# A change to a kernel

A Trainium2 kernel in raw Bass. Each change is traced through the code before it is run; then its result is given, and at the end why.

## The inputs

From the reference program:

~~~python
D_MODEL = 1024
BATCH = 1
SEQ = 512
DEPTH = 2
CHUNK = 64
N_META = 16
N_A = DEPTH // 2
N_B = DEPTH - N_A
D_FF = 2816
POOL_WINDOWS = (2, 4, 8, 16)
N_POOL_GROUPS = len(POOL_WINDOWS)
POOL_GROUP = D_MODEL // N_POOL_GROUPS
N_HEADS = 8
QK_NOPE = 64
QK_ROPE = 32
V_HEAD = 64
KV_RANK = 256
Q_RANK = 384
ROPE_THETA = 10000.0
Q_BLOCK = 128
EPS = 1e-6
DEPTH_2 = 1
HEAD_DIM = 64
W_ATTN = N_HEADS * HEAD_DIM
C_CONF = D_MODEL // 2
CONF_WIDTH = 31
C_SC = D_MODEL // 2
SC_WIDTH = 3
N_BRANCH = 3
D_FF_2 = ((8 * D_MODEL + 2) // 3 + 255) // 256 * 256
BLOCK_Q = 128
SPLIT_SIZES = (W_ATTN, W_ATTN, W_ATTN, C_CONF, C_CONF, C_SC, C_SC, C_SC, N_BRANCH * D_MODEL)
SPLIT_IDX = tuple(int(i) for i in np.cumsum(SPLIT_SIZES)[:-1])
N_IN = int(sum(SPLIT_SIZES))
_drawn_inputs = setup_inputs
def setup_inputs(seed=0):
    out = dict(first_inputs(seed))
    for name, value in second_inputs(seed + 1).items():
        if name != "x":
            out[name + "_2"] = value
    return out
def setup_inputs(seed=0):
    import zlib
    import numpy as np
    out = dict(_drawn_inputs(seed))
    spreads = {}
    factors = {'kv_in_norm': 3.573,
     'kv_latent_norm': 3.584,
     'q_latent_norm': 4.994,
     'q_norm_g_2': 7.58,
     'k_norm_g_2': 7.648,
     'conf_dw_b_2': 5.107,
     'conf_ln_g_2': 3.375,
     'conf_ln_b_2': 8.0,
     'gate_b_2': 8.0}
    for name, (base, spread) in spreads.items():
        noise = np.random.default_rng([zlib.crc32(name.encode()), seed]).standard_normal(out[name].shape)
        drawn = base * np.exp(spread * noise) if base else spread * noise
        out[name] = __import__('jax').numpy.asarray(drawn.astype(out[name].dtype))
    for name, factor in factors.items():
        out[name] = (out[name] * factor).astype(out[name].dtype)
    return out
~~~

## The kernel

This version passes the check below. Parts that the changes do not touch are left out, as marked.

~~~python
from contextlib import ExitStack
import numpy as np
import concourse.bass as bass
from concourse import mybir
F32 = mybir.dt.float32
F32R = mybir.dt.float32r
ALU = mybir.AluOpType
ACT = mybir.ActivationFunctionType
AX_X = mybir.AxisListType.X
P = 128
D = 1024
KD = D // P
# ... lines 13 to 20 left out
KP = KD // 2
# ... lines 22 to 36 left out
SLOTS = 4
BANK = 512
# ... lines 39 to 47 left out
for _n, _k in (("ffn1_norm", 16), ("mix_norm", 16), ("ffn2_norm", 16), ("pool_scale", 8),
# ... lines 49 to 52 left out
    GAIN[_n] = sum(n for _, n in GAIN.values()), _k
NGAIN = sum(n for _, n in GAIN.values())
# ... lines 55 to 137 left out
USERS = [[] for _ in LOADS]
# ... lines 139 to 172 left out
    after = {"z": 3, "r": 1, "o": 1}
# ... lines 174 to 180 left out
def program(nc, w, out, C):
    C.start()
    at = C.at
    ctx = ExitStack()
    with ctx:
        def sem(name):
            return ctx.enter_context(nc.semaphore(name))
# ... lines 188 to 307 left out
        ztok = [slice(a, a + P) for a in (max(0, min(t - POOL_W[-1], T1 - P)) for t, _ in zout)]
# ... lines 309 to 318 left out
        ps = ctx.enter_context(nc.psum_tensor("ps", [P, 2 * SLOTS, BANK], F32))
# ... lines 320 to 327 left out
        def slot(name, T):
            s = C.slot.get(name, 0)
            return ps[:, 2 * s:2 * s + 2, 0:HALF] if T == T1 else ps[:, 2 * s, 0:T]
        def like(ap, T):
            return pairs(ap) if T == T1 else ap
        def halves(s, T):
            return ps[:, 2 * s:2 * s + 2, 0:T // 2]
        def flat(s):
            return ps[:, 2 * s:2 * s + 2, :].rearrange("p c n -> p (c n)")
# ... lines 337 to 348 left out
        pe_done = sem("pe_done")
# ... lines 350 to 371 left out
        def _(sp):
# ... lines 373 to 462 left out
        def _(pool):
# ... lines 464 to 496 left out
        def _(pe):
# ... lines 498 to 516 left out
            def product(s, T, wcol, sl, rhs, start, stop):
# ... lines 518 to 520 left out
                for n, (lhs, r) in enumerate(((wh, aH_), (wh, aL_), (wl, aH_))):
                    for c, (a, b) in enumerate(parts):
                        ins = nc.tensor.matmul(ps[:, 2 * s + c, 0:b - a], lhs, r[:, a:b],
                                               start=start and n == 0, stop=stop and n == 2,
                                               skip_group_check=True)
# ... lines 526 to 534 left out
            def stats(name, s, src, lhs, ev):
                pe.wait_ge(dve_done, at("dve", ev))
                for n, ap in enumerate(src):
                    T = ap.shape[1]
                    cuts = [(0, HALF), (HALF, T1)] if T == T1 else [(0, T)]
                    for c, (a, b) in enumerate(cuts):
                        ins = nc.tensor.matmul(ps[:, 2 * s + c, 0:b - a], lhs, ap[:, a:b],
                                               start=n == 0, stop=n == len(src) - 1,
                                               skip_group_check=True)
# ... lines 544 to 552 left out
                borrow(f"f{f}", ftok(f), s, f"ss:f{f}:{KD - 1}")
            def first_iteration(f):
                T = ftok(f)
                TH = T // 2
                bH, bL = blocks[f]
                st = f"gu{f}0"
                slots = {"g": (3, 1), "u": (2, 0)}
                runs = [("g1", None), ("g2", None)]
                if f < 2:
                    runs += [("u1", 0), ("u2", 0), ("u1", 1), ("u2", 1)]
                else:
                    runs += [("u1", None), ("u2", None)]
                for p, only in runs:
                    i, what, e = PLAIN.index(p), p[0], int(p[1]) - 1
                    b = XI[(1, 2)[e]]
                    if only == 1:
                        if p == "u1":
                            ffn_stats(f, 0)
                    else:
                        weights(U0[st] + i)
                    for j, k in ([(j, k) for k in range(KP) for j in range(2)] if p == "g1" else
                                 [(j, k) for j in range(2) for k in range(KP) if only in (None, j)]):
                        if e == 0 and k == 0:
                            group(f"{st}:0:{what}{j}", ("dve", f"rd:{st}:0:{what}{j}"), slots[what][j])
                        if what == "g" and j == 0:
                            pe.wait_ge(dve_done, at("dve", f"xp:f{f}:{4 * e + k}"))
                        s = slots[what][j]
                        c = k * 2 * P + j * P
                        wh, wl = (t[:, (U0[st] + i) % RING, c:c + P] for t in (wH, wL))
                        for q, (lhs, x) in enumerate(((wh, bH), (wh, bL), (wl, bH))):
                            for half in range(2):
                                ins = nc.tensor.matmul(ps[:, 2 * s + half, 0:TH], lhs, x[:, b + half, k, :],
                                                       start=e == k == q == 0,
                                                       stop=e == 1 and k == KP - 1 and q == 2,
                                                       skip_group_check=True)
                        if k == KP - 1 and (e or j):
                            done(ins, f"{st}:0:{p}.{j}")
                    if p == "g1" and f > 2:
                        ffn_stats(f, 0)
            def ffn(f):
                T = ftok(f)
                TH = T // 2
                bH, bL = blocks[f]
                aH, aL = hidden[f]
                turn = 0
                for part, n in enumerate(PAIRS):
                    st = f"gu{f}{part}"
                    for it in range(n):
                        u = first_unit(f, part, it)
                        x, y, z = (0, 3)[turn % 2], 1, 2
                        turn += 1
                        if part == it == 0:
                            first_iteration(f)
                            continue
                        for i, p in enumerate(turns(part, it)):
                            weights(u + i)
                            if p == 1:
                                s = group(f"{st}:{it}:x", ("dve", f"rd:{st}:{it}:x"), x)
                            elif p == 5:
                                s = group(f"{st}:{it}:y", ("dve", f"rd:{st}:{it}:y"), y)
                            elif p == 2:
                                s = group(f"{st}:{it}:z", ("dve", f"rd:{st}:{it}:z"), z)
                            elif p == 6:
                                s = x
                                pe.wait_ge(act_done, at("act", f"{st}:{it}:c1"))
                            elif p == 3:
                                s = y
                                pe.wait_ge(act_done, at("act", f"{st}:{it}:c5"))
                            elif p == 7:
                                s = x
                                pe.wait_ge(act_done, at("act", f"{st}:{it}:c6"))
                            else:
                                s = x
                            for j in range(2):
                                if p == 4:
                                    pe.wait_ge(dve_done, at("dve", f"{st}:{it}:u22{j}"))
                                for k in range(KP):
                                    if part == 0 and it == 1 and j == 0 and p in (4, 5, 6, 7):
                                        pe.wait_ge(dve_done, at("dve", f"x{p}:f{f}:{k}"))
                                    c = k * 2 * P + j * P
# ... lines 633 to 642 stand in the diff
                    st = f"dn{f}{part}"
                    u = U0[st]
                    order = (3 - x, 1, 2, x)
                    for dg in range(2):
                        sl = []
                        for js in down_steps(n, dg, part):
                            for j in js:
                                weights(u + dg * n + j)
                            for d in range(4):
                                if js[0] == 0:
                                    sl.append(group(f"{st}:{4 * dg + d}", None, order[d]))
                                for fl in range(2 * js[0], 2 * js[-1] + 2):
                                    j, e = fl // 2, fl % 2
                                    if dg == 0 and d == 0 and e == 0:
                                        pe.wait_ge(dve_done, at("dve", f"gu{f}{part}:{j}:lo"))
                                    ins = product(sl[d], T, e * 512 + d * P, (u + dg * n + j) % RING,
                                                  (aH[:, fl, :], aL[:, fl, :]),
                                                  fl == 0, fl == 2 * n - 1)
                                if js[-1] == n - 1:
                                    done(ins, f"{st}:{4 * dg + d}")
                            if js[-1] < n - 1:
                                done(ins, f"{st}:u{dg * n + js[-1]}")
                count[0] = 0
            def transposed(dst, src, n):
                return nc.tensor.transpose(dst, src, ident[0:n, 0:n])
            ffn(0)
            for j in range(2):
                weights(U0["pool"] + j)
            sl = {}
            def maps(t, gs):
                if t not in sl:
                    sl[t] = group(f"zt:{t}", ("act", f"zt:{t}"))
                for g in gs:
                    for a in range(2):
                        k = 2 * g + a
                        if t == 0:
                            pe.wait_ge(dve_done, at("dve", f"xl:pool:{k}"))
                        c = (g % 2 * 2 + a) * 2 * P
                        wh, wl = (x[:, (U0["pool"] + g // 2) % RING, c:c + 2 * P] for x in (wH, wL))
                        xh, xl = (x[:, k, ztok[t]] for x in (xH0, xL0))
                        for n, (lhs, r) in enumerate(((xh, wh), (xh, wl), (xl, wh))):
                            ins = nc.tensor.matmul(ps[:, 2 * sl[t] + g // 2, g % 2 * 2 * P:(g % 2 + 1) * 2 * P],
                                                   lhs, r, start=a == 0 and n == 0, stop=a == 1 and n == 2,
                                                   skip_group_check=True)
                if g == len(POOL_W) - 1:
                    done(ins, f"zt:{t}")
            last = len(POOL_W) - 1
            for t in range(2):
                maps(t, range(last))
            maps(0, [last])
            s = group("st:pool")
            pe.wait_ge(dve_done, at("dve", f"ss:pool:{KD - 1}"))
            for c in range(NT + 1):
                ins = nc.tensor.matmul(ps[:, 2 * s, c:c + 1], ss[:, ztok[c]], ones[:, 0:1],
                                       start=c == 0, stop=c == NT, skip_group_check=True)
            done(ins, "st:pool")
            maps(1, [last])
            for t in range(2, NT + 1):
                maps(t, range(last + 1))
            pe.wait_ge(s_b, 16)
            count[0] = 0
            for d in range(KD):
                s = group(f"pool:{d}")
                band = bands[:, d // 2, :]
                for t, (o, end) in enumerate(zout):
                    if d == 0:
                        pe.wait_ge(act_done, at("act", f"zt:{t}"))
                    b0 = (P if t else 0) + o - ztok[t].start
                    for lo, hi in ((o, min(end, HALF)), (max(o, HALF), end)):
                        if lo < hi:
                            bank, b = (0, lo) if lo < HALF else (1, lo - HALF)
                            ins = nc.tensor.matmul(ps[:, 2 * s + bank, b:b + hi - lo], zt[:, t, d * P:(d + 1) * P],
                                                   band[:, b0 + lo - o:b0 + hi - o], start=True, stop=True)
                done(ins, f"pool:{d}")
            ffn(1)
            sl = [group(f"dkv:{d}", ("act", f"clat{d}") if d < KKV else None) for d in range(3)]
            for j in range(4):
                weights(U0["dkv"] + j)
                for d in range(3):
                    for a in range(2):
# ... lines 723 to 754 left out
            for t in range(NT + 1):
# ... lines 756 to 758 left out
                for k in range(KKV):
                    wh, wl = (x[:, sl_, k * 512:(k + 1) * 512] for x in (wH, wL))
                    ch, cl = (x[:, k, a:a + P] for x in (cnH, cnL))
                    for n, (lhs, r) in enumerate(((ch, wh), (ch, wl), (cl, wh))):
                        ins = nc.tensor.matmul(ps[:, 2 * s, :], lhs, r, start=k == 0 and n == 0,
                                               stop=k == KKV - 1 and n == 2, skip_group_check=True)
# ... lines 765 to 775 left out
            for what, hd, i in mla_order():
                s = group(f"mla:{what}{hd}:{i}", {"S": ("act", f"mla:e{hd}:{i}"),
                                                  "T": ("act", f"mla:t{hd}:{i}")}.get(what))
                b0, b1 = ps[:, 2 * s, :], ps[:, 2 * s + 1, :]
# ... lines 780 to 794 left out
                else:
                    pe.wait_ge(act_done, at("act", f"mla:t{hd}:{NT - 1}"))
                    cols = slice(hd // 2 * P, (hd // 2 + 1) * P)
                    for j in range(NT):
                        nc.tensor.matmul(b0[:, j * P:], vreal[:, j, cols], pT[:, hd % 2, j, j * P:],
                                         start=j == 0, stop=False, skip_group_check=True)
                    ins = nc.tensor.matmul(b0[:, :], vmeta[:, cols], pmT[:, hd % 2, :], start=False, stop=True,
                                           skip_group_check=True)
# ... lines 803 to 838 left out
            def head_stats(n):
                for f in range(2 * n, 2 * n + 2):
                    pe.wait_ge(act_done, at("act", f"sq:qk:{f}"))
                    done(nc.tensor.matmul(ps[0:2 * NH, 1, :], hsum[:, f * 2 * NH:(f + 1) * 2 * NH],
                                          sq[:, f % 2, 0:SEQ], start=f == 0, stop=f == NH - 1,
                                          skip_group_check=True), f"st:qk:{f}")
            def head_scales(a, b):
                for f in range(a, b):
                    pe.wait_ge(dve_done, at("dve", "hr" if f < 3 else f"qkn{f - 3}"))
                    done(nc.tensor.matmul(ps[:, f % 3 * 2 + 3, :], heads[0:2 * NH, f * P:(f + 1) * P],
                                          rl[0:2 * NH, 0:SEQ], start=True, stop=True), f"hr:{f}")
            for n in range(4):
# ... lines 851 to 857 left out
                if n == 2:
                    s = group("rcol")
                    for t in range(NT):
                        ins = nc.tensor.matmul(ps[:, 2 * s, t:t + 1], rs[0:1, t * P:(t + 1) * P],
                                               ones[0:1, 0:1], start=t == 0, stop=t == NT - 1,
                                               skip_group_check=True)
# ... lines 864 to 866 left out
            for j in range(4):
                weights(U0["v"] + j)
                for t in range(NT):
                    for a in range(2):
# ... lines 871 to 873 left out
                        for n, (lhs, r) in enumerate(((ch, wh), (ch, wl), (cl, wh))):
                            ins = nc.tensor.matmul(ps[:, 2 * sl[t], :], lhs, r, start=k == 0 and n == 0,
                                                   stop=k == KD - 1 and n == 2, skip_group_check=True)
# ... lines 877 to 884 left out
            def logits(hd):
# ... lines 886 to 890 left out
                for j in reversed(range(NT)):
                    b = ps[:, 2 * j + 1, :]
                    n = SEQ - j * P
                    nc.tensor.matmul(b[:, 0:n], k2[:, hd // 2, j * P:(j + 1) * P], qpad[:, j * P:],
                                     start=True, stop=False, skip_group_check=True)
                    done(nc.tensor.matmul(b[:, 0:P], maskR[:, 0, :], maskR[:, 1, :], start=False, stop=False,
                                          skip_group_check=True), f"z{hd}:{j}")
            def sums(hd):
                for j in reversed(range(NT)):
                    b = ps[:, 2 * j + 1, :]
                    pe.wait_ge(dve_done, at("dve", f"sp{hd}:{j}"))
                    ins = nc.tensor.matmul(b[:, 0:SEQ - j * P], ntri, spl(j), start=False, stop=j == NT - 1,
                                           skip_group_check=True)
                    if later(j):
                        pe.wait_ge(dve_done, at("dve", f"later{hd}:{j}"))
                    for o, t in later(j):
                        ins = nc.tensor.matmul(b[:, o:o + t.shape[-1]], none_, t, start=False,
                                               stop=o + t.shape[-1] == SEQ - j * P, skip_group_check=True)
                    done(ins, f"r{hd}:{j}")
            def values(hd):
                b = ps[:, 2 * NT - 1, :]
                for j in reversed(range(NT)):
                    pe.wait_ge(act_done, at("act", f"a{hd}:{j}"))
                    ins = nc.tensor.matmul(b[:, j * P:], v2[:, j, hd // 2 * P:(hd // 2 + 1) * P], attn(j),
                                           start=j == NT - 1, stop=j == 0, skip_group_check=True)
# ... lines 916 to 966 left out
        def _(act):
# ... lines 968 to 1072 left out
            def gating(f, part, it, before, kept_back=None):
# ... lines 1074 to 1076 left out
                TH = T // 2
                reads = before and (part or it > 1)
                u = first_unit(f, part, it)
                def copy(i, slot_name, p, name, *reads):
# ... lines 1081 to 1083 left out
                    fn(nc.scalar.activation(kept[:, i, :, 0:TH], halves(C.slot.get(f"{st}:{it}:{slot_name}", 0), T),
                                            ACT.Copy), f"{st}:{it}:{name}")
                def silu(h):
                    on_dve(f"{st}:{it}:g{h}")
                    fn(nc.scalar.activation(t2[:, :, h * TH:(h + 1) * TH], t1[:, :, h * TH:(h + 1) * TH], ACT.Silu),
# ... lines 1089 to 1117 left out
            def hidden_high(f, name):
                fl = 2 * int(name.split(":")[1])
# ... lines 1120 to 1224 left out
            for what, hd, i in mla_order():
# ... lines 1226 to 1233 left out
                elif what == "T":
# ... lines 1235 to 1237 left out
                    fn(nc.scalar.activation(pT[:, hd % 2, 0:i + 1, i * P:(i + 1) * P],
                                            ps[:, 2 * s, 0:(i + 1) * P].rearrange("p (j q) -> p j q", j=i + 1),
                                            ACT.Copy))
                    fn(nc.scalar.activation(pmT[0:NMETA, hd % 2, i * P:(i + 1) * P], ps[0:NMETA, 2 * s + 1, 0:P],
                                            ACT.Copy), f"mla:t{hd}:{i}")
                else:
                    on_pe(f"mla:V{hd}:{i}")
                    r = slice(hd % 2 * DV, hd % 2 * DV + DV)
                    fn(nc.scalar.activation(oH[r, hd // 2, 0:SEQ], ps[r, 2 * s, :], ACT.Copy), f"oh{hd}")
# ... lines 1247 to 1279 left out
            def softplus(hd):
                for j in reversed(range(NT)):
                    on_pe(f"z{hd}:{j}")
                    fn(nc.scalar.activation(spl(j), ps[:, 2 * j + 1, 0:SEQ - j * P], ACT.Abs), f"abs{hd}:{j}")
# ... lines 1284 to 1291 left out
            for what, *at_ in blend_order() + [("end",)]:
                if what == "z":
                    softplus(*at_)
                elif what == "r":
                    hd, = at_
                    for j in reversed(range(NT)):
                        on_pe(f"r{hd}:{j}")
                        fn(nc.scalar.activation(attn(j), ps[:, 2 * j + 1, 0:SEQ - j * P], ACT.Exp), f"a{hd}:{j}")
# ... lines 1300 to 1364 left out
        def _(dve):
# ... lines 1366 to 1499 left out
            def up_first(f, name):
                T = ftok(f)
                TH = T // 2
# ... lines 1503 to 1506 left out
                do(V.tensor_tensor(m[:, :, 0:TH], halves(C.slot.get(name + ":x", 0), T), t2[:, :, 0:TH], ALU.mult),
                   "rd:" + name + ":x", name + ":m")
            def hidden_low(f, name):
                fl = 2 * int(name.split(":")[1])
# ... lines 1511 to 1564 left out
            def gating(f, part, it, before, gain):
# ... lines 1566 to 1568 left out
                TH = T // 2
# ... lines 1570 to 1572 left out
                def gate(h):
                    t = t1[:, :, h * TH:(h + 1) * TH]
                    own()
                    do(V.tensor_tensor(t, t, r[:, h:h + 1, :].broadcast_to([P, 2, TH]), ALU.mult), f"{name}:g{h}")
                def second_gate():
                    on_pe(f"{name}:3.1")
                    on_act(f"{name}:c6")
                    do(V.tensor_tensor(t1[:, :, TH:T], y, kept[:, 2, :, 0:TH], ALU.add), f"rd:{name}:y", f"{name}:b")
                    gate(1)
                def first_gate():
                    on_pe(f"{name}:2.1")
                    on_act(f"{name}:c1")
                    do(V.tensor_tensor(t1[:, :, 0:TH], z, kept[:, 0, :, 0:TH], ALU.add), f"rd:{name}:z", f"{name}:a")
                    gate(0)
                for i, p in enumerate(turns(part, it)):
# ... lines 1588 to 1592 left out
                    elif p == 7:
# ... lines 1594 to 1596 left out
                        for j in range(2):
                            on_pe(f"{name}:7.{j}")
                            do(V.tensor_tensor(m[:, j, TH:T], x[:, j, :], kept[:, 1, j, 0:TH], ALU.add), f"{name}:u22{j}")
# ... lines 1600 to 1616 left out
                    elif p == 4:
                        if part == len(PAIRS) - 1:
                            for hh in (1, 0):
                                half = t2[:, :, hh * TH:(hh + 1) * TH]
                                on_act(f"{name}:silu{hh}")
                                do(V.tensor_tensor(half, half, r[:, hh:hh + 1, :].broadcast_to([P, 2, TH]), ALU.mult),
# ... lines 1623 to 1625 left out
                        do(V.tensor_tensor(m[:, :, TH:T], m[:, :, TH:T], t2[:, :, TH:T], ALU.mult), f"up:{name}")
# ... lines 1627 to 1789 left out
            for what, hd, i in order:
# ... lines 1791 to 1804 left out
                else:
                    on_act(f"oh{hd}")
                    r = slice(hd % 2 * DV, hd % 2 * DV + DV)
                    do(V.tensor_tensor(oL[r, hd // 2, 0:SEQ], ps[r, 2 * s, :], f32(oH[r, hd // 2, 0:SEQ]),
# ... lines 1809 to 1847 left out
            do(V.tensor_scalar(var[hrows, 0:SEQ], ps[hrows, 1, :], 1.0 / DV, EPS, ALU.mult, ALU.add), "var:qk")
# ... lines 1849 to 1853 left out
            def head_norm(a, b):
                for f in range(a, b):
                    on_pe(f"hr:{f}")
                    t = (q2, k2)[f // 4][:, f % 4, :]
                    do(V.scalar_tensor_tensor(t, t, gcol(("q_norm_g_2", "k_norm_g_2")[f // 4], 0),
                                              ps[:, f % 3 * 2 + 3, :], ALU.mult, ALU.mult), f"qkn{f}")
# ... lines 1860 to 1928 left out
            for what, *at_ in blend_order() + [("end",)]:
                since = what if what in ahead else since
                if what == "r":
                    hd, = at_
                    for j in reversed(range(NT)):
                        on_act(f"ln{hd}:{j}")
                        do(V.scalar_tensor_tensor(spl(j), ps[:, 2 * j + 1, 0:SEQ - j * P], 0.0, spl(j),
# ... lines 1936 to 1945 left out
                elif what == "o":
# ... lines 1947 to 1949 left out
                    do(V.tensor_copy(o2[r, hd // 2, :], ps[r, 2 * NT - 1, :]), f"rd:o2:{hd}")
# ... lines 1951 to 1960 left out
                if what == "z" and hd % 2 == 0 and hd or what == "end":
# ... lines 1962 to 2066 left out
def _layout(inputs):
    a = {n: np.ascontiguousarray(v) for n, v in inputs.items()}
    gains = []
    for n, (_, k) in GAIN.items():
# ... lines 2071 to 2096 left out
~~~

## The check

Each version is built for the chip and then run in the instruction-level simulator with its race detector on. The run must end, and the outputs must be finite and agree with the reference within bounds. A version can fail by a data race, a semaphore race, a deadlock, NaN or inf, wrong values, a read of memory that it has not written, or a refusal by the build. The simulator fills memory that was never written with NaN and refuses most reads of bytes that still belong to an earlier tile.

## Change 1, to the kernel above

~~~diff
--- before.py
+++ after.py
@@ -633,10 +633,12 @@
                                     wh, wl = (t[:, (u + i) % RING, c:c + P] for t in (wH, wL))
                                     xh, xl = (t[:, XI[p], k, :] for t in (bH, bL))
                                     for q, (lhs, rhs) in enumerate(((wh, xh), (wh, xl), (wl, xh))):
-                                        ins = nc.tensor.matmul(ps[:, 2 * s + j, 0:TH], lhs, rhs,
-                                                               start=p in (1, 5, 2) and k == q == 0,
-                                                               stop=p in (2, 3, 4) and k == KP - 1 and q == 2,
-                                                               skip_group_check=True)
+                                        begin = p in (1, 5, 2) and k == q == 0
+                                        again = f > 1 and begin and p == 2 and it == n - 1 and j == 0
+                                        for _ in range(1 + again):
+                                            ins = nc.tensor.matmul(ps[:, 2 * s + j, 0:TH], lhs, rhs, start=begin,
+                                                                   stop=p in (2, 3, 4) and k == KP - 1 and q == 2,
+                                                                   skip_group_check=True)
                                 done(ins, f"{st}:{it}:{p}.{j}")
                             if f == 2 and part == 0 and it == 1 and p == 3:
                                 borrow("kv", T1, 3 - x, f"ss:kv:{KKV - 1}")
~~~

### Trace

1. The diff has one hunk, in the PE body, function `ffn`, the inner `q` loop.
   - `start=p in (1, 5, 2) and k == q == 0` moves into a local `begin`.
   - A new local `again` is true for `f > 1`, `begin`, `p == 2`, `it == n - 1`, `j == 0`.
   - `for _ in range(1 + again)` issues the same matmul once or twice into `ps[:, 2 * s + j, 0:TH]`. `stop` keeps its expression. No wait, increment, semaphore, tag or buffer changes.

2. Python values first. `k == q == 0` is a bool and `p in (...)` is a bool, so `begin` is a bool. `again` is a chain of bools, hence a bool, and `1 + again` is 1 or 2, never 0, so `ins` is always assigned. The precedence of the old start expression equals that of `begin`. Could `n` mean something else here? It comes from `for part, n in enumerate(PAIRS)`. The printed loops inside use `u, x, y, z, i, p, s, j, k, c, q`; none rebinds `n`. The later uses `down_steps(n, dg, part)` and `fl == 2 * n - 1` still need the same value. The name `_` is a new local of `ffn` and nothing printed in `ffn` reads it.

3. Which trips are doubled? For f = 0 or 1: none. For f = 2 and up, each part: only the last iteration, and within it p = 2, j = 0, k = 0, q = 0. If a part 0 had n = 1, its only iteration is `first_iteration(f)` followed by `continue`, so nothing is doubled. So there is at most one extra matmul per part.

4. Values on a doubled trip. At p == 2, `s = group(..., z)` with z = 2, so s = 2 if the slot number is what `group` returns. With j = 0 the bank is 2*2 + 0 = 4, columns 0 to TH. First issue: start true, clears the bank's bits and overwrites with wh*xh. Second issue: start true again, clears the bits and overwrites with the same product. Does the product count twice? No: the Trainium skill's PSUM page says a `first_mm` matmul overwrites rather than adds. Had start been false on the repeat, the sum would hold 2*wh*xh; here it holds one. Next, q = 1 has start false and finds its bits set, so it accumulates onto one copy; the rest of k up to KP-1 = 3 follows.

5. Does the second clear destroy a partial sum in bank 4? The clear covers the whole bank. Nothing has been issued into this group's bank 4 before k = q = 0 except the first copy. The j = 1 half goes to bank 5, a different bank, later. The x and y groups of this iteration lie in x (slot 0 or 3: banks 0,1 or 6,7) and in y = 1 (banks 2,3). None is bank 4. The borrow of `3 - x` uses slot 3 or 0, also not 2. The original start already cleared this same bank an instruction earlier, so apart from the bits that the first copy set, no bits remain that only the repeat could clear.

6. `stop` on the repeat: p = 2 is in (2, 3, 4), but `k == KP - 1` needs k = 3 while k = 0, so it is false on both copies. `skip_group_check=True` stands on both, so the group check is not engaged by a second start in an open group.

7. Ordering against other engines. The earlier reader of slot z is `first_gate` on DVE, which increments under `rd:{name}:z`; `group(f"{st}:{it}:z", ("dve", f"rd:{st}:{it}:z"), z)` precedes both copies. Is the repeat late enough to hit a reader of this group? The reader waits `on_pe(f"{name}:2.1")`, raised by `done(ins, f"{st}:{it}:{p}.{j}")` after j = 1's last matmul, long after k = q = 0 of j = 0. The Trainium skill's TensorE page states that matmuls start and complete in program order, so the two same-address writes are ordered.

8. Reads of the repeat: `wh` in ring slot (u + i) % RING and `xh` from `bH`, identical to the first copy. `weights(u + i)` comes before both. The ring slot can be refilled only after a later PE signal than this matmul; `done` stays after the k loop and takes the last `ins`, so the release still covers the extra read.

9. Semaphore counts: `done` is called once per j as before, outside the repeat loop, so `pe_done` values keep matching `at`. Operand shapes and dtypes are those of the first copy, legal for the PE, TH unchanged.

10. Weighing: the riskiest access is the second start write to bank 4; it is closed by the overwrite semantics of start and by nothing having accumulated there between the copies. The cost is a few extra matmuls. The forecast is that the version passes.

Verdict before the run: it passes the check (chance of passing: 96 in 100).

### Result

The version passed the check. It also gave the right result on a Trainium2 chip.

## Why change 1 passed

A near version failed with a data race:

~~~text
PsumBankConflict: PSUM bank conflict (core 0): PE WRITE(ps) and the earlier PE WRITE(ps) both use PSUM bank 7, partitions 0-31, and nothing orders them: the earlier instruction is PE instruction #6541 and engine PE is only synchronized with PE instructions through #6517. PSUM collision: two Tensor Engine matmuls from different row tiles (stationary operands at SBUF partitions 0 and 64, tiling mode 64x128) write the same PSUM bank quadrant (partitions 0-127 and 0-127) without ordering. The PE array runs different row tiles of one tiling mode concurrently; on trn2 this is NRT error 1004 (PSUM_COLLISION) at 4 or more fp32 columns per matmul and silently wrong sums at 1-2 columns.
[cut]
~~~

From that version to this one:

~~~diff
--- before.py
+++ after.py
@@ -634,10 +634,9 @@
                                     xh, xl = (t[:, XI[p], k, :] for t in (bH, bL))
                                     for q, (lhs, rhs) in enumerate(((wh, xh), (wh, xl), (wl, xh))):
-                                        end = k == KP - 1 and q == 2
-                                        split = f > 1 and p == 4 and it == n - 1 and j == 1 and end
-                                        for a, b in ((0, P // 2), (P // 2, P)) if split else ((0, P),):
-                                            ins = nc.tensor.matmul(ps[:, 2 * s + j, 0:TH], lhs[a:b], rhs[a:b],
-                                                                   start=p in (1, 5, 2) and k == q == 0,
-                                                                   stop=p in (2, 3, 4) and end and b == P,
+                                        begin = p in (1, 5, 2) and k == q == 0
+                                        again = f > 1 and begin and p == 2 and it == n - 1 and j == 0
+                                        for _ in range(1 + again):
+                                            ins = nc.tensor.matmul(ps[:, 2 * s + j, 0:TH], lhs, rhs, start=begin,
+                                                                   stop=p in (2, 3, 4) and k == KP - 1 and q == 2,
                                                                    skip_group_check=True)
                                 done(ins, f"{st}:{it}:{p}.{j}")
~~~

The change issues one product twice into one PSUM bank, so two things could break: the sum and the order of writes. Both copies carry `start=begin`. By the Trainium skill's PSUM page, a starting matmul clears the bits of its bank and overwrites, so the product of `wh` and `xh` counts once. With z = 2 and j = 0 the bank is 2*2 + 0 = 4, and no other partial sum of the group is in it yet.

The order holds because both copies use the whole `lhs` and `rhs`, hence the same rows of the array. The near version took `lhs[a:b], rhs[a:b]` over 0 to 64 and 64 to 128, which made two row tiles. Its message names stationary operands at partitions 0 and 64, mode 64x128, and bank 7. That fits p = 4, j = 1, s = x = 3, since 2*3 + 1 = 7; which f and part it was is not printed. The deciding rule comes from the message and the skill: row tiles of one mode run concurrently and may not write one bank × quadrant unordered. The full `lhs, rhs` of this version keeps clear of it.

The trace in hindsight. Step 4 decided it: the second start overwrites, and the right values confirm that. Step 5's banks recount correctly: slots 0, 1, 2 and 3 give 0,1, 2,3, 4,5 and 6,7.

Step 7 leans on "matmuls start and complete in program order" without its exception. The skill's PSUM page bars different row tiles from one bank unless software orders them. The conclusion stands here because both copies take full-height operands, which the step did not check.

Its "earlier reader of slot z is `first_gate`" rests on left-out lines: the body of `group` and `PAIRS` are not printed, and after `first_iteration` or a down product slot 2 had another user. Step 8's ring refill is likewise unprinted. The pass settles both doubts for this kernel.

To carry over. When a matmul is repeated or split into the same PSUM bank, check both the start flag of each copy and whether the copies' stationary operands start in different row tiles; program order alone does not cover the latter.
